# A change to a kernel

A Trainium2 kernel in Tile. Each change is traced through the code before it is run; then its result is given, and at the end why.

## The inputs

From the reference program:

~~~python
D_MODEL = 1024
BATCH = 1
SEQ = 512
DEPTH = 2
GRID_W = 64
CTX_LEN = 256
EPS = 1e-6
LN_EPS = 64e-5
MIX_W = D_MODEL
CHUNK = 128
A_GROUPS = 4
A_WIDTH = MIX_W // 2
A_GDIM = A_WIDTH // A_GROUPS
B_HEAD = 64
B_WIDTH = MIX_W // 2
B_HEADS = B_WIDTH // B_HEAD
DECAY_LORA = 64
AAA_LORA = 64
GATE_LORA = 128
C_WIDTH = MIX_W
C_HEADS = 4
C_HEAD = C_WIDTH // C_HEADS
QKV_BLOCK = 4
C_CHUNK = 128
D_FF = 2816
N_EVEN = (DEPTH + 1) // 2
N_ODD = DEPTH // 2
AB_IN = 2 * A_WIDTH + 3 * B_WIDTH + 2 * DECAY_LORA + 2 * AAA_LORA + GATE_LORA
C_IN = 2 * C_WIDTH + 4 * C_HEADS
kernel_name = 'hybrid_gmlp_rwkv7_mlstm_dit_block'
_first_inputs = setup_inputs
_narrow_inputs = setup_inputs
~~~

The reference program's inputs, by name, type and shape:

~~~text
x: float32 [1, 512, 1024]
c: float32 [1, 1024]
ctx: float32 [1, 256, 1024]
c_ctx: float32 [1024]
ada_w: float32 [2, 1024, 6144]
ada_b: float32 [2, 6144]
norm_mix_pre: float32 [2, 1024]
norm_mix_post: float32 [2, 1024]
norm_ffn_pre: float32 [2, 1024]
norm_ffn_post: float32 [2, 1024]
ffn_up: float32 [2, 1024, 5632]
ffn_conv: float32 [2, 3, 3, 2816]
ffn_conv_b: float32 [2, 2816]
ffn_down: float32 [2, 2816, 1024]
ab_w_in: float32 [1, 1024, 2944]
ab_w_out: float32 [1, 1024, 1024]
a_ws: float32 [1, 4, 128, 128]
a_bs: float32 [1, 4, 128]
a_gv: float32 [1, 4, 128]
b_shift: float32 [1, 3, 1536]
b_w0: float32 [1, 2, 512]
b_w_up: float32 [1, 2, 64, 512]
b_a0: float32 [1, 2, 512]
b_a_up: float32 [1, 2, 64, 512]
b_g_up: float32 [1, 128, 512]
b_kk: float32 [1, 512]
b_ka: float32 [1, 512]
b_rk: float32 [1, 8, 64]
b_ln_g: float32 [1, 8, 64]
b_ln_b: float32 [1, 8, 64]
c_w_in: float32 [1, 1024, 2064]
c_w_out: float32 [1, 1024, 1024]
c_conv: float32 [1, 3, 1024]
c_conv_b: float32 [1, 1024]
c_wq: float32 [1, 256, 4, 4]
c_wk: float32 [1, 256, 4, 4]
c_wv: float32 [1, 256, 4, 4]
c_bi: float32 [1, 2, 4]
c_bf: float32 [1, 2, 4]
c_norm: float32 [1, 4, 256]
c_skip: float32 [1, 1024]
~~~

## The kernel

This version passes the check below. Parts that the changes do not touch are left out, as marked.

~~~python
import math
from contextlib import ExitStack, nullcontext
import numpy as np
import concourse.bass as bass
import concourse.tile as tile
from concourse import mybir
F32 = mybir.dt.float32
F32R = mybir.dt.float32r
AF = mybir.ActivationFunctionType
ALU = mybir.AluOpType
PSUM = bass.MemoryType.PSUM
DRAM = bass.MemoryType.DRAM
P = 128
D = 1024
KT = 8
T = 768
TC = 256
# ... lines 18 to 29 left out
PC = _Cols()
# ... lines 31 to 54 left out
for _n in ("ident", "maskA", "B64", "Cen"):
    CC.add(_n, 128)
CC.add("qmask", 32)
def build(tc, *args, **kw):
    with ExitStack() as ctx:
        _build(ctx, tc, *args, **kw)
def _build(ctx, tc, xall, par, cst, ada_w, ada_t, w_in, w_out, ffn_up, ffn_down, lora, wsT, a_bs, c_in, c_gate, c_out, mneg, parf, parm, out):
    nc = tc.nc
    cp = ctx.enter_context(tc.tile_pool(name="const", bufs=1))
    dr = ctx.enter_context(tc.tile_pool(name="dram", bufs=1, space=DRAM))
    sm = ctx.enter_context(tc.tile_pool(name="small", bufs=1))
    pp = ctx.enter_context(tc.tile_pool(name="psum", bufs=1, space=PSUM))
    turn = {}
    def bank(name, role):
        turn[role] = turn.get(role, -1) + 1
        return pp.tile([P, 512], F32, tag=role[turn[role] % len(role)], name=name)
    par_s = cp.tile([P, PC.n], F32, name="par_s")
    nc.scalar.dma_start(par_s, par)
# ... lines 73 to 80 left out
    ident = cc("ident")
# ... lines 82 to 85 left out
    class strm:
        pool, rawp, raw, hi, lo = None, None, 2, 2, 2
        sub = nc.vector
    def load_raw(src, name, pool=None, w=1024):
        raw = (pool or strm.rawp).tile([P, 1024], F32, tag="raw", name=f"raw_{name}", bufs=strm.raw)[:, :w]
        nc.sync.dma_start(raw if len(src.shape) == 2 else raw.rearrange("p (a t) -> p a t", t=src.shape[-1]), src)
        return raw
    def load_w(src, name, pool=None, bufs=2, rawp=None, fine=False):
        raw = load_raw(src, name, rawp)
        pool, nh, nl = (pool, bufs, bufs) if pool else (strm.pool, strm.hi, strm.lo)
        hi = pool.tile([P, 1024], F32R, tag="hi", name=f"hi_{name}", bufs=nh)
        lo = pool.tile([P, 1024], F32R, tag="lo", name=f"lo_{name}", bufs=nl)
        for c in (slice(0, 1024),) if not fine else (slice(0, 512), slice(512, 1024)):
            nc.scalar.activation(hi[:, c], raw[:, c], AF.Copy)
            strm.sub.tensor_tensor(lo[:, c], raw[:, c], hi[:, c].bitcast(F32), ALU.subtract)
        return hi, lo
    def split(h, hi, lo):
        nc.vector.tensor_copy(hi, h)
        nc.vector.tensor_tensor(lo, h, hi.bitcast(F32), ALU.subtract)
    mm = nc.tensor.matmul
    V = nc.vector
    A = nc.scalar
    G = nc.gpsimd
    silu = cp.tile([P, KT, 32], F32, name="silu")
    nc.vector.memset(silu, 0.0)
    nc.scalar.activation(silu[:, :, 0], pc("cvec", 0, 8), AF.Silu)
    nc.scalar.activation(silu[:, :, 1], pc("cctx", 0, 8), AF.Silu)
# ... lines 113 to 124 stand in the diff
                    nc.tensor.matmul(pb[32 * q:32 * q + 32, :], silu[:, kt, :],
# ... lines 126 to 132 stand in the diff
            nc.tensor.transpose(pt[:, j * 128:j * 128 + 32 * m], sb[:32 * m, j * 128:(j + 1) * 128], ident[:32 * m, :32 * m])
        o = PC.at["ada_b0"][0]
        for cnd in range(2):
            V.tensor_tensor(mod[0][:, cnd, g * 16:g * 16 + 4 * m].rearrange("p (q j) -> p q j", q=m),
                            pt.rearrange("p (j q r) -> p q j r", j=4, q=4)[:, :m, :, cnd],
                            par_s[:, o + g * 16:o + g * 16 + 4 * m].rearrange("p (q j) -> p q j", q=m), ALU.add)
    srow = dr.tile([16, P], F32, name="srow")
    def silu_rows(role):
        t = sm.tile([P, 2, KT], F32, tag="srt", name="srt")
        V.tensor_copy(t, silu[:, :, 0:2].rearrange("p k c -> p c k"))
        pt = bank("srp", role)
        nc.tensor.transpose(pt[0:16, 0:P], t.rearrange("p c k -> p (c k)"), ident)
# ... lines 145 to 147 left out
    def ada_sums(rows, place):
        sb = []
        for q in range(4):
            sb.append(rows(q))
            nc.sync.dma_start(sb[q], srow.rearrange("(o r) p -> o (r p)", o=1)[:, q * 512:q * 512 + 512].to_broadcast([P, 512]))
        for i in range(56):
# ... lines 154 to 156 left out
            for h in range(2):
                raw = place(f"am{i}{h}", "raw")
                nc.sync.dma_start(raw, ada_t[i, :, h * 512:h * 512 + 512])
                for cnd in range(2):
                    V.scalar_tensor_tensor(place(f"aj{i}{h}{cnd}", "junk"), raw, 1.0, sb[cnd * 2 + h], ALU.mult, ALU.mult,
                                           accum_out=acc[:, cnd, h:h + 1])
                yield
            G.tensor_tensor(acc[:, :, 0], acc[:, :, 0], acc[:, :, 1], ALU.add)
            G.tensor_scalar(mod[l][:, :, c], acc[:, :, 0], par_s[:, o:o + 1], None, ALU.add)
# ... lines 166 to 174 left out
    def rstd_of(a, b, name):
        r = sm.tile([P, 1], F32, tag="rstd", name=f"rstd_{name}", bufs=6)
        G.tensor_scalar(r, a, b, EPS, ALU.add, ALU.add)
        G.tensor_tensor(r, r, eps_t[:, 2:3], ALU.pow)
# ... lines 179 to 184 left out
    def norm_T(l, which, xt, hT, pool, scaled, t0, nt, cnd, role):
# ... lines 186 to 188 left out
        xs = []
        for i in range(t0, t0 + nt):
            q = []
            for hf in range(2):
                q.append(sm.tile([P, 1], F32, tag="sq", name=f"sn_{l}{which}{i}{hf}", bufs=12))
# ... lines 194 to 196 left out
            xs.append(scaled(i))
            for hf in range(2):
                c = slice(hf * 512, hf * 512 + 512)
                V.tensor_scalar(xs[-1][:, c], xt[i][:, c], r, None, ALU.mult)
        w = nt * 128
        for kt in range(KT):
            pt = bank(f"nT_{l}{which}{t0}{kt}", role)
            for i in range(nt):
                nc.tensor.transpose(pt[:, i * 128:(i + 1) * 128], xs[i][:, kt * 128:(kt + 1) * 128], ident)
            h = pool.tile([P, 512], F32, tag="hf", name=f"hf_{l}{which}{t0}{kt}", bufs=2)
            A.activation(h[:, :w], pt[:, :w], AF.Identity, scale=g[:, cnd, kt:kt + 1],
                         bias=mod[l][:, cnd, sh * 8 + kt:sh * 8 + kt + 1])
            split(h[:, :w], hh[:, kt], hl[:, kt])
    def proj_pass(unit, hT, name, role, g):
        wh = unit[0].rearrange("p (k c) -> p k c", k=KT)
        wl = unit[1].rearrange("p (k c) -> p k c", k=KT)
        p = bank(f"{'pc' if g else 'pl'}_{name}", role)[:, :(TL, TC)[g]]
        hh, hl = hT[2 * g:2 * g + 2]
        for kt in range(KT):
            mm(p, wh[:, kt, :], hh[:, kt], start=(kt == 0), stop=False)
            mm(p, wh[:, kt, :], hl[:, kt], start=False, stop=False)
            mm(p, wl[:, kt, :], hh[:, kt], start=False, stop=(kt == KT - 1))
# ... lines 219 to 221 left out
    def h_tiles(pool, name, ctx_too=True):
        return [(pool[tg] if isinstance(pool, dict) else pool).tile([P, KT, w], F32R, tag=f"{tg}_{hl}", name=f"{name}_{tg}{hl}")
                for tg, w in (("lat", TL), ("ctx", TC))[:2 if ctx_too else 1] for hl in ("hi", "lo")]
    def conv3(dst, src, w0, w1, w2, n, bias=None):
        if bias is None:
# ... lines 227 to 230 left out
        nc.vector.scalar_tensor_tensor(dst[:, 0:n - 1], src[:, 1:n], w2, dst[:, 0:n - 1], ALU.mult, ALU.add)
    mixd = dr.tile([8, P, T], F32, name="mixd")
    def woven(*gens):
        live = [[g[0], 0, g[1], g[2] if len(g) > 2 else 0.0] for g in gens]
        while live:
            k = min(range(len(live)), key=lambda j: live[j][3] + (1 - live[j][3]) * (live[j][1] + 0.5) / live[j][2])
# ... lines 237 to 242 left out
    def weave(*gens):
        for _ in woven(*gens):
            pass
    def part_of(g, n):
        for _ in range(n):
            next(g)
            yield
    def run(gen):
        for _ in gen:
            pass
    grow = [dr.tile([4, D], F32, name=f"grow{l}") for l in range(2)]
    def gate_rows(l, which, role):
# ... lines 255 to 259 left out
        pt = bank(f"ggt{l}{which}", role)
        nc.tensor.transpose(pt[0:16, 0:P], gg.rearrange("p a b -> p (a b)"), ident)
# ... lines 262 to 264 left out
    with ExitStack() as lx:
        keep = lx.enter_context(tc.tile_pool(name="keep0", bufs=1))
        sgd = keep.tile([P, T], F32, name="sgd")
        tx = ExitStack()
        wkT = tx.enter_context(tc.tile_pool(name="inv0", bufs=1, side="right"))
        rx = ExitStack()
        wkR = rx.enter_context(tc.tile_pool(name="strm0", bufs=1, side="right"))
        hx = ExitStack()
        hp = hx.enter_context(tc.tile_pool(name="hT0", bufs=1, side="right"))
        hT = h_tiles(hp, "h0")
        strm.pool, strm.rawp, strm.sub = wkR, wkR, nc.gpsimd
        with ExitStack() as nx:
            npool = nx.enter_context(tc.tile_pool(name="nrm0", bufs=1))
# ... lines 278 to 282 left out
            for _ in range(KT):
                next(ag)
            xT = npool.tile([P, KT, T], F32, name="xT0")
            for (t0, nt, c0) in ((2, 4, 0), (0, 2, TL)):
# ... lines 287 to 294 left out
                for kt in range(KT):
                    pt = bank(f"nT_00{t0}{kt}", "243501")
                    for i in range(nt):
                        nc.tensor.transpose(pt[:, i * 128:(i + 1) * 128], xt[t0 + i][:, kt * 128:(kt + 1) * 128], ident)
                    (A.copy if kt % 2 else V.tensor_copy)(xT[:, kt, c0:c0 + w], pt[:, :w])
# ... lines 300 to 303 left out
            for (cnd, c0, w) in ((0, 0, TL), (1, TL, TC)):
                hh, hl = hT[2 * cnd:2 * cnd + 2]
                for kt in range(KT):
                    h = xT[:, kt, c0:c0 + w]
                    sc, sh = gsc[(0, 0)][:, cnd, kt:kt + 1], mod[0][:, cnd, kt:kt + 1]
                    A.activation(hh[:, kt], h, AF.Identity, scale=sc, bias=sh)
                    V.tensor_scalar(h, h, sc, sh, ALU.mult, ALU.add)
# ... lines 311 to 317 stand in the diff
        nc.scalar.dma_start(lw, lora[:, 0:1024])
        wsT_s = wkR.tile([P, 512], F32, name="wsT_s")
        scm = wkP.tile([P, T], F32, name="scm")
        G.memset(scm, 1.0)
        G.memset(scm.rearrange("p (c t) -> p c t", t=64)[:, :, 0:1], 0.0)
        hw0 = wkP.tile([P, 16], F32, name="hw0")
        V.tensor_scalar(hw0[:, 0:8], pc("w0", 0, 8), 0.5, None, ALU.mult)
# ... lines 325 to 329 left out
        maskA = cc("maskA")
# ... lines 331 to 333 left out
        prbank = lambda name: bank(name, "2435")
        def unit(col, name):
            return proj_cm(load_w(w_in[col], f"win{col}"), hT, name, "01")
        def lora_in(i, dst, fn, sc):
            pl, pcx = lps[i] if i < 2 else unit(20 + i, f"lora{i}")
            A.activation(dst[:, 0:TC], pcx, fn, scale=sc)
            A.activation(dst[:, TC:T], pl, fn, scale=sc)
        def conv_tile(col, pool, tag, name, bufs=1):
            pl, pcx = unit(col, name)
            y = pool.tile([P, T], F32, tag=tag, name=name, bufs=bufs)
            ci = col - 8
            for (a, n, src) in ((0, TC, pcx), (TC, TL, pl)):
                conv3(y[:, a:a + n], src, pc("shift0", ci), pc("shift1", ci), pc("shift2", ci), n)
            return y
        def bcast_mm(lhsT, rhs, name, bk):
            pb = bk(f"{name}b")
            mm(pb[:, :TC], lhsT, rhs[:, 0:TC], start=True, stop=True)
            pa = bk(f"{name}a")
            mm(pa, lhsT, rhs[:, TC:T], start=True, stop=True)
            return ((slice(0, TC), pb[:, :TC]), (slice(TC, T), pa))
# ... lines 354 to 360 stand in the diff
        def set_part(ct, k):
            o = 0
            for kk_, n in SET:
                if kk_ == k:
                    return setd[ct][:, o:o + n]
                o += n
        c3 = lambda t: t.rearrange("p (c t) -> p c t", t=64)
        def prep_e(ct, kT, rT):
            s = st[ct]
            W = lambda tag, name: wkP.tile([P, T], F32, tag=tag, name=f"{name}{ct}", bufs=TMP if tag == "tmp" else 1)
            sq = W("tmp", "sq")
            A.activation(sq, kT, AF.Square, scale=pc("kk", ct))
            rn = W("tmp", "rn")
# ... lines 374 to 377 left out
            kk = W("kk", "kk")
            V.scalar_tensor_tensor(kk, kT, pc("kk", ct), rn, ALU.mult, ALU.mult)
            kkh = W("kkh", "kkh")
            A.activation(kkh, kk, AF.Copy, scale=-0.5)
            yield
            kds = s["bv"]
            RBv = s["RB"].rearrange("p (u a t) -> p u a t", a=2, t=64)
            LBv = s["LB"].rearrange("p (u a t) -> p u a t", a=2, t=64)
            for d in range(2):
                n = f"{ct}_{d}"
                r0 = 64 * d
                def up(wofs, src, nm):
                    w = lw[r0:r0 + 64, wofs + ct * 128:wofs + ct * 128 + 128]
                    pb = prbank(f"{nm}b{n}")
                    mm(pb[:, :TC], w, src[r0:r0 + 64, 0:TC], start=True, stop=True)
                    pa = prbank(f"{nm}a{n}")
                    mm(pa, w, src[r0:r0 + 64, TC:T], start=True, stop=True)
# ... lines 395 to 397 left out
                sg = W("tmp", f"sg{d}_")
# ... lines 399 to 402 left out
                a = W("tmp", f"a{d}_")
# ... lines 404 to 407 left out
                cs = W("tmp", f"cs{d}_")
                V.tensor_tensor_scan(cs, scm, sg, 0.0, ALU.mult, ALU.add)
                Pe = wkP.tile([P, 12, 65], F32, tag="Pe", name=f"Pe{n}", bufs=2)
                G.memset(Pe[:, :, 0:1], 1.0)
                A.activation(Pe[:, :, 1:65], c3(cs), AF.Exp, scale=-0.5 * EH)
                Pi = W("tmp", f"Pi{d}_")
                A.activation(Pi, cs, AF.Exp, scale=0.5 * EH)
                G.tensor_copy(s["PL"][:, d * 12:d * 12 + 12], Pe[:, :, 64])
                yield
                rb, lb = RBv[:, d * 12:d * 12 + 12], LBv[:, d * 12:d * 12 + 12]
                V.tensor_tensor(rb[:, :, 0, :], c3(rev(kk, d)), Pe[:, :, 0:64], ALU.mult)
# ... lines 419 to 429 stand in the diff
                    G.tensor_tensor(kds, kds, rev(a, 1), ALU.add)
                yield
# ... lines 432 to 440 stand in the diff
            RBv = s["RB"].rearrange("p (u a t) -> p u a t", a=2, t=64)
            LBv = s["LB"].rearrange("p (u a t) -> p u a t", a=2, t=64)
            NF = wkT.tile([P, 2, 32, 32], F32, tag="NF", name=f"NF{ct}")
            G.memset(NF[:, 0, 24:32, :], 0.0)
            for g8 in range(3):
# ... lines 446 to 453 stand in the diff
                    cpy = e.copy if e is A else e.tensor_copy
                    cpy(NF[b0:b0 + 32, :, us, :].rearrange("p a u t -> p u a t"),
                        p3[b0:b0 + 32].rearrange("p u (a t) -> p u a t", a=2))
# ... lines 457 to 465 stand in the diff
            NF = s["NF"]
            Ai = wkT.tile([P, 32, 32], F32, tag="Ai", name=f"Ai{ct}")
            V.transpose(Ai, NF[:, 0].rearrange("p u t -> p t u"))
            On = wkT.tile([P, 24, 32], F32, tag="On", name=f"On{ct}")
            V.transpose(On, NF[:, 1, 0:24])
            Ti = wkT.tile([P, 32, 32], F32, tag="Ti", name=f"Ti{ct}")
            G.memset(Ti, 0.0)
            G.memset(Ti.rearrange("p a b -> p (a b)")[:, 0:1024:33], 1.0)
            for s_ in range(31):
                m = 31 - s_
                for e, tag, c0, c1 in ((V, "fs", 0, min(s_ + 1, SPLIT)), (G, "fg", SPLIT, s_ + 1)):
                    w = c1 - c0
# ... lines 478 to 480 left out
                    tpv = tp[:, :m * w].rearrange("p (a b) -> p a b", b=w)
                    e.tensor_tensor(tpv, Ai[:, s_ + 1:32, s_:s_ + 1].to_broadcast([P, m, w]),
                                    Ti[:, s_:s_ + 1, c0:c1].to_broadcast([P, m, w]), ALU.mult)
                    e.tensor_tensor(Ti[:, s_ + 1:32, c0:c1], Ti[:, s_ + 1:32, c0:c1], tpv, ALU.add)
                if s_ % 3 == 2:
                    yield
            Td = wkT.tile([P, 32, 32], F32, tag="Ai", name=f"Td{ct}")
# ... lines 488 to 494 stand in the diff
                G.memset(TT[b0 + 32:b0 + 64, :, 0:32], 0.0)
                A.copy(TT[b0:b0 + 32, :, 0:32], tdu[b0:b0 + 32, 0:24, :])
                A.copy(TT[b0 + 32:b0 + 64, :, 32:64], tdu[b0 + 32:b0 + 64, 0:24, :])
            yield
            Wm = wkT.tile([P, 24, 32], F32, tag="Ai", name=f"Wm{ct}")
            for (u0, nu) in ((0, 16), (16, 8)):
                for b0 in (0, 64):
                    pw = prbank(f"w{ct}{u0}{b0}")
                    for k in range(nu):
                        mm(pw[b0:b0 + 32, k * 32:k * 32 + 32], On[b0 + 32:b0 + 64, u0 + k, :],
                           TT[b0 + 32:b0 + 64, u0 + k, 32:64], start=True, stop=True)
                    A.copy(Wm[b0:b0 + 32, u0:u0 + nu, :], pw[b0:b0 + 32, 0:nu * 32].rearrange("p (u t) -> p u t", t=32))
                yield
            for (u0, nu) in ((0, 16), (16, 8)):
                for b0 in (0, 64):
                    pw = prbank(f"t{ct}{u0}{b0}")
                    for k in range(nu):
                        mm(pw[b0:b0 + 32, k * 32:k * 32 + 32], Tn[b0:b0 + 32, :, u0 + k],
                           Wm[b0:b0 + 32, u0 + k, :], start=True, stop=True)
# ... lines 514 to 558 stand in the diff
            for i in range(12):
# ... lines 560 to 600 stand in the diff
                                mm(out(pb, 2, d, h), LT[:, 4 * d + j, h * 64:h * 64 + 64], W[:, 4 * d + j, h], start=True, stop=True)
                            Sn[k] = w2("S", k, n, 2)
                            for d in range(2):
                                pl = s["PL"][:, us[d]:us[d] + 1]
                                if i:
                                    V.scalar_tensor_tensor(Sn[k][:, d], reg(pb, 2)[:, d], pl, sp[k][:, d], ALU.mult, ALU.add)
# ... lines 607 to 619 stand in the diff
                S = Sn
                yield
        def finish(cts, y2, roles):
            cbank = [lambda name, r=r: bank(name, r) for r in roles]
            parts = (slice(0, TC), slice(TC, T))
            work = []
            for k, ct in enumerate(cts):
                y, yc = y2[:, k], late["p"].tile([P, T], F32, tag="ep", name=f"yc{ct}", bufs=2)
                work.append((ct, yc, y, cbank[k]))
# ... lines 629 to 637 left out
            for ct, yc, y, b in work:
# ... lines 639 to 641 left out
                for sl in parts:
                    V.scalar_tensor_tensor(yc[:, sl], yc[:, sl], pc("ln_b", ct), st[ct]["bv"][:, sl], ALU.add, ALU.add)
# ... lines 644 to 648 left out
        def sgu(g):
            role = "7" if g == 3 else "67"
            pl, pcx = unit(g, f"u{g}")
            ug = wkR.tile([P, T], F32, tag="ug", name=f"ug{g}", bufs=1)
            A.activation(ug[:, 0:TC], pcx, AF.Gelu_apprx_tanh)
            A.activation(ug[:, TC:T], pl, AF.Gelu_apprx_tanh)
            yield
            pl, pcx = unit(4 + g, f"vg{g}")
            vg = wkR.tile([P, T], F32, tag="vg", name=f"vg{g}", bufs=1)
            A.activation(vg[:, 0:TC], pcx, AF.Gelu_apprx_tanh)
            A.activation(vg[:, TC:T], pl, AF.Gelu_apprx_tanh)
            bsb = wkR.tile([P, P], F32, tag="bsb", name=f"bsb{g}")
            nc.sync.dma_start(bsb, a_bs[:, g * 128:g * 128 + 128].to_broadcast([P, P]))
            yield
            for (t0, nt) in ((0, 2), (2, 4)):
                pt = bank(f"vt{g}{t0}", role)
                for i in range(nt):
                    tk = t0 + i
                    nc.tensor.transpose(pt[:, i * 128:i * 128 + 128], vg[:, tk * 128:tk * 128 + 128], ident)
                vns = []
                for i in range(nt):
# ... lines 670 to 675 left out
                    vns.append(vn)
                pz = bank(f"pz{g}{t0}", role)
                for i in range(nt):
                    mm(pz[:, i * 128:i * 128 + 128], vns[i], wsT_s[:, g * 128:g * 128 + 128], start=True, stop=True)
# ... lines 680 to 682 left out
                V.scalar_tensor_tensor(o.rearrange("p (a q) -> p a q", q=128),
                                       pz[:, 0:w].rearrange("p (a q) -> p a q", q=128), pc("a_gv", g),
                                       bsb.unsqueeze(1).to_broadcast([P, nt, 128]),
# ... lines 686 to 689 left out
        def ada_job(jobs, pool, rawb, *how):
            for g in jobs:
                yield from ada_gen(g, pool, "7", rawb, *how)
        def kr(ct):
            st[ct] = {}
            for c0, tag in ((12, "kT"), (8, "rT")):
                st[ct][tag] = conv_tile(c0 + ct, wkP, tag, f"{tag}{ct}", 2)
                yield
        def v(ct):
            st[ct]["vT"] = conv_tile(16 + ct, wkS, "vT", f"vT{ct}")
# ... lines 700 to 703 left out
        def start_prep(ct):
            PLt = keep.tile([P, 24], F32, name=f"PL{ct}")
            st[ct]["PL"] = PLt
            for k, n in SET:
                if k not in ("vT", "TT"):
                    st[ct][k] = wkS.tile([P, n], F32, tag=k, name=f"{k}{ct}")
            return prep_e(ct, st[ct]["kT"], st[ct]["rT"])
        TMP = 5
# ... lines 712 to 718 left out
        def part(n):
            for _ in range(n):
                next(SG)
                yield
        NA = (4, 6, 6)
        run(kr(0))
        weave((start_prep(0), 8), (chained(v(0), kr(1), part(0)), 3 + 0))
        run(prep_n(0))
        for ct in range(3):
            n = NA[ct]
            weave((prep_t(ct, prbank), 13, 0.0), (chained(start_prep(ct + 1), prep_n(ct + 1)), 9 + 3, 0.0),
                  (chained(v(ct + 1), *([kr(ct + 2)] if ct < 2 else []), part(n)), 3 + n, 0.0))
        run(SG)
# ... lines 732 to 769 stand in the diff
            tx.close()
            late["p"] = lx.enter_context(tc.tile_pool(name="late0", bufs=1))
            late["lwg"] = late["p"].tile([P, 512], F32, name="lwg")
            nc.scalar.dma_start(late["lwg"], lora[:, 1024:1536])
        def preps(cts, g):
            for ct in cts:
                if g == 0:
# ... lines 777 to 788 stand in the diff
            if b < 5:
                kk_, gg_ = blocks[b + 1]
                todo.append((preps(pairs[kk_], gg_), 10))
            if b == 0:
                todo.append((inverse(), 13))
            elif b < 3:
                todo.append((part_of(ada, 8), 8))
            elif b == 3:
                for ct in range(2):
                    load_bv(ct)
                F01 = finish((0, 1), ys[0], ("7", "7"))
                todo.append((part_of(F01, 5), 5))
            elif b == 4:
                todo.append((F01, 6))
            weave(*todo)
            if b == 2:
                ys.append(late["p"].tile([P, 2, T], F32, name="y23"))
                C.append(chains(pairs[1], ys[1]))
                run(ada)
                gate_rows(0, 0, "7")
                scale_vec(0, 1)
            if b == 4:
                load_bv(2)
        run(finish((2, 3), ys[1], ("2367", "4501")))
    def gate_bcast(l, which, cnd, pool, name):
        gb = gbp.tile([P, D], F32, tag="gb", name=f"gb_{name}")
        r = which * 2 + cnd
        nc.sync.dma_start(gb, grow[l][r:r + 1, :].to_broadcast([P, D]))
        return gb
    def post(o, gb, xin, xout, pool, name, dst=None):
        sq = []
        for hf in range(2):
            q = sm.tile([P, 1], F32, tag="sq", name=f"sq_{name}{hf}", bufs=12)
            j = pool.tile([P, 512], F32, tag="cv", name=f"jk_{name}{hf}", bufs=3)
            A.activation(j, o[hf], AF.Square, scale=1.0 / 32, accum_out=q)
            sq.append(q)
        r = rstd_of(sq[0], sq[1], f"p_{name}")
        for hf in range(2):
# ... lines 827 to 830 left out
            if dst is not None:
                nc.sync.dma_start(dst[:, sl], xout[:, sl])
    def down(tiles, role, kord, weight, lhs, name, tail, done):
        o = {i: [bank(f"o{name}{i}{hf}", role) for hf in range(2)] for i in tiles}
        def step(i, k, w, lh, halves=(0, 1)):
            for hf in halves:
# ... lines 837 to 839 left out
                hi, lo = lh[0][:, j * 128:j * 128 + 128], lh[1][:, j * 128:j * 128 + 128]
                mm(o[i][hf], hi, w[0][:, c], start=f, stop=False)
                mm(o[i][hf], hi, w[1][:, c], start=False, stop=False)
                mm(o[i][hf], lo, w[0][:, c], start=False, stop=e)
# ... lines 844 to 854 left out
    def ffn(l, xt, hT, ctx_too, after, final=None, beneath=None):
        with ExitStack() as fx:
            hidp = fx.enter_context(tc.tile_pool(name=f"fhid{l}", bufs=1))
# ... lines 858 to 860 left out
            sp = fx.enter_context(tc.tile_pool(name=f"fs{l}", bufs=1))
            fill = beneath(sp) if beneath else None
            for j in range(NH):
                strm.sub = V
                ua = load_w(ffn_up[l, j], f"fa{l}{j}")
                strm.sub = G if beneath else V
# ... lines 867 to 873 left out
                cv = sp.tile([P, TL], F32, tag="cv", name=f"cv{l}{j}", bufs=3)
# ... lines 875 to 877 left out
                for ky in range(3):
                    for kx in range(3):
# ... lines 880 to 883 left out
                        c0, c1 = max(0, -dx), 64 - max(0, dx)
                        dv = dst[:, r0:r1, c0:c1]
                        V.scalar_tensor_tensor(dv, src[:, r0 + dy:r1 + dy, c0 + dx:c1 + dx], fw(ky * 3 + kx), dv,
# ... lines 887 to 889 left out
                if ctx_too:
                    cvc = sp.tile([P, TC], F32, tag="cvc", name=f"cvc{l}{j}", bufs=2)
# ... lines 892 to 894 left out
                for _ in range(5 if beneath else 0):
                    next(fill, None)
            strm.sub = V
            def group(cnd):
                tiles = (2, 3, 4, 5) if cnd == 0 else (0, 1)
                w = (TL, TC)[cnd]
                gb = gate_bcast(l, 1, cnd, sp, f"f{l}{cnd}")
                def lhs(k):
                    hi = sp.tile([P, 512], F32R, tag="hhi", name=f"hhi{l}{cnd}{k}", bufs=3)[:, :w]
                    lo = sp.tile([P, 512], F32R, tag="hlo", name=f"hlo{l}{cnd}{k}", bufs=3)[:, :w]
                    A.activation(hi, hid[cnd][:, k], AF.Copy)
                    V.tensor_tensor(lo, hid[cnd][:, k], hi.bitcast(F32), ALU.subtract)
                    return hi, lo
                def done(i, o):
                    post(o, gb, xt[i], xt[i], sp, f"f{l}{i}", final[(i - 2) * 128:(i - 1) * 128] if l else None)
                return down(tiles, "0246" if cnd else "02461357", list(range(NH)),
# ... lines 911 to 918 left out
            if ctx_too:
                g = group(1)
                run(part_of(g, 6))
                xs = hidp.tile([P, 4, D], F32, tag="hid0", name="xs_lat")
                after(sp, 0, lambda i: xs[:, i - 2])
                run(g)
                xc = hidp.tile([P, 2, D], F32, tag="hid1", name="xs_ctx")
                after(sp, 1, lambda i: xc[:, i])
    strm.sub, strm.hi, strm.lo = nc.vector, 3, 3
    xp = ctx.enter_context(tc.tile_pool(name="x", bufs=1))
    H = {tg: ctx.enter_context(tc.tile_pool(name=f"H{tg}", bufs=1, side="right")) for tg in ("lat", "ctx")}
    xcx = ExitStack()
    xcp = ctx.enter_context(tc.tile_pool(name="xc", bufs=1))
    xt = [(xcp if i < 2 else xp).tile([P, D], F32, name=f"x{i}") for i in range(6)]
    strm.pool = ctx.enter_context(tc.tile_pool(name="strm", bufs=1))
    gbp = ctx.enter_context(tc.tile_pool(name="gatebc", bufs=1))
    strm.rawp = ctx.enter_context(tc.tile_pool(name="strmr", bufs=1))
    with ExitStack() as ox:
        wrp = ox.enter_context(tc.tile_pool(name="worw", bufs=1))
        wp = [ox.enter_context(tc.tile_pool(name=f"wo{k}", bufs=1)) for k in range(KT)]
        op = ox.enter_context(tc.tile_pool(name="op0", bufs=1))
        aT = h_tiles(H, "a0")
        kord = [0, 1, 2, 3, 4, 5, 6, 7]
        W, gbs, xin = {}, {}, {}
        for k in kord:
            W[k] = load_w(w_out[k], f"wo{k}", wp[kord.index(k)], 1, wrp, True)
            m = load_raw(mixd[k, :, TC:T], f"mixl{k}", None, TL)
            A.copy(aT[0][:, k], m)
            V.tensor_tensor(aT[1][:, k], m, aT[0][:, k].bitcast(F32), ALU.subtract)
        for k in (0, 4):
            m = load_raw(mixd[k:k + 4, :, 0:TC].rearrange("k p t -> p k t"), f"mixc{k}").rearrange("p (k t) -> p k t", k=4)
            A.copy(aT[2][:, k:k + 4], m)
            V.tensor_tensor(aT[3][:, k:k + 4], m, aT[2][:, k:k + 4].bitcast(F32), ALU.subtract)
        def group(tiles, cnd, role):
# ... lines 953 to 957 left out
            return down(tiles, role, kord, lambda k: W[k], lambda k: [aT[2 * cnd + e][:, k] for e in range(2)],
# ... lines 959 to 963 left out
        wspare = lambda n, i: wp[n // 2].tile([P, D], F32, tag=("hi", "lo")[n % 2], name=f"xs0{i}")
# ... lines 965 to 967 left out
    xd = dr.tile([4, P, D], F32, name="xd")
# ... lines 969 to 977 left out
    def beneath(pool):
        def rows(q):
            return pool.tile([P, 512], F32, tag=("hhi", "hf")[q // 2], name=f"srb{q}", bufs=3 - q // 2)
        def place(name, kind):
            return pool.tile([P, 512], F32, tag=("hhi", "hlo")[kind == "raw"], name=name, bufs=3)
        return ada_sums(rows, place)
    ffn(0, xt, hT, True, to_layer1, None, beneath)
    xcx.close()
    hT = hT1
    with ExitStack() as ox:
        with ExitStack() as lx:
            pk = lx.enter_context(tc.tile_pool(name="pers1", bufs=1))
            wk = lx.enter_context(tc.tile_pool(name="wk1", bufs=1))
# ... lines 991 to 998 left out
            nmd = dr.tile([R, TL], F32, name="nmd")
            csd = dr.tile([R, 6], F32, name="csd")
            gx = ExitStack()
            rw = gx.enter_context(tc.tile_pool(name="rows", bufs=1, side="right"))
            cols = {}
            def gates():
                rn = rw.tile([R, 4, T], F32, name="rn")
                u = load_w(c_gate, "cgate")
                pl, pcx = proj_cm(u, hT, "gates", "01")
# ... lines 1008 to 1010 left out
                for dst, p0, bcol in ((li, 0, "c_bi"), (lf, 64, "c_bf")):
                    for d in range(2):
                        q = slice(32 * d, 32 * d + 32)
                        pq = slice(p0 + 32 * d, p0 + 32 * d + 32)
                        for (a, b, src) in ((0, TC, pcx), (TC, T, pl)):
# ... lines 1016 to 1090 left out
            def front(h):
# ... lines 1092 to 1094 left out
                for k2 in range(2):
                    ct = 2 * h + k2
                    u = load_w(c_in[ct], f"cin{ct}")
                    pl, pcx = proj_cm(u, hT, f"xm{ct}", "016")
# ... lines 1099 to 1110 left out
                for k2 in range(2):
                    ct = 2 * h + k2
                    u = load_w(c_in[8 + ct], f"cin{8 + ct}")
                    pl, _ = proj_cm(u, hT, f"z{ct}", "016", False)
# ... lines 1115 to 1119 left out
            def qkv(h):
# ... lines 1121 to 1123 left out
                vt = wk.tile([P, 6, 258], F32, tag="vtok", name=f"vtok{h}")
# ... lines 1125 to 1156 left out
            def back(h):
                qT, kT, kt_, vt = qk[h]
# ... lines 1159 to 1216 left out
            def head_out(h):
# ... lines 1218 to 1224 left out
                for k2 in range(2):
# ... lines 1226 to 1229 left out
                    xs = xcs[k2][0][:, TC:T]
# ... lines 1231 to 1248 left out
        with tc.tile_pool(name="op1", bufs=1) as op2:
# ... lines 1250 to 1260 left out
def host_pack(inputs):
    f = {k: np.asarray(v) for k, v in inputs.items()}
    par = np.zeros((P, PC.n), np.float32)
    def put(name, v, cols=PC, dst=par):
# ... lines 1265 to 1316 left out
    return dict(
        xall=np.concatenate([f["ctx"][0], f["x"][0]], 0).reshape(6, P, D),
        par=par, cst=cst,
# ... lines 1320 to 1333 left out
def kernel(**inputs):
# ... lines 1335 to 1339 left out
    for name, a in packed.items():
        a = np.ascontiguousarray(a)
        arrays[f"in_{name}_dram"] = a
        args.append(nc.dram_tensor(f"in_{name}_dram", a.shape, mybir.dt.from_np(a.dtype), kind="ExternalInput").ap())
# ... lines 1344 to 1348 left out
~~~

## The check

Each version is built for the chip and then run in the instruction-level simulator with its race detector on. The run must end, and the outputs must be finite and agree with the reference within bounds. A version can fail by a data race, a semaphore race, a deadlock, NaN or inf, wrong values, a read of memory that it has not written, or a refusal by the build. The simulator fills memory that was never written with NaN and refuses most reads of bytes that still belong to an earlier tile. Tile gives a tile its slot at its first write; tiles of one tag take their slots in the order in which the code first writes them, while other ready work may be reordered; a deadlock over slots is found when the kernel is built.

## Change 1, to the kernel above

~~~diff
--- before.py
+++ after.py
@@ -113,12 +113,13 @@
     mod = [cp.tile([P, 2, 48], F32, name=f"mod{l}") for l in range(2)]
     def ada_gen(g, pool, tag, rawb, cols=1024, rtag="araw", width=None):
         n = min(2048, 5120 - g * 2048)
+        width, cols = width or cols, min(cols, n)
         m = n // 512
         pb = bank(f"ada_{g}", tag)
         for kt in range(KT):
             for c0 in range(0, n, cols):
                 pl = pool[(c0 // cols) % len(pool)] if isinstance(pool, list) else pool
-                raw = pl.tile([P, width or cols], F32, tag=rtag, name=f"ada{g}{kt}{c0}", bufs=rawb)[:, :cols]
+                raw = pl.tile([P, width], F32, tag=rtag, name=f"ada{g}{kt}{c0}", bufs=rawb)[:, :cols]
                 nc.sync.dma_start(raw, ada_w[kt, :, g * 2048 + c0:g * 2048 + c0 + cols])
                 for q2 in range(cols // 512):
                     q = c0 // 512 + q2
@@ -126,7 +127,7 @@
                                      raw[:, q2 * 512:(q2 + 1) * 512],
                                      start=(kt == 0), stop=(kt == KT - 1))
             yield
-        sb = (pool[0] if isinstance(pool, list) else pool).tile([P, width or 512], F32, tag=rtag, name=f"adasb_{g}", bufs=rawb)[:, :512]
+        sb = (pool[0] if isinstance(pool, list) else pool).tile([P, width], F32, tag=rtag, name=f"adasb_{g}", bufs=rawb)[:, :512]
         V.tensor_copy(sb[:32 * m], pb[:32 * m])
         pt = bank(f"adat_{g}", tag)
         for j in range(4):
@@ -311,7 +312,8 @@
                     V.tensor_tensor(hl[:, kt], h, hh[:, kt].bitcast(F32), ALU.subtract)
                 for i in range(2):
                     lps[i].append(proj_pass(lw01[i], hT, f"lora{i}", "0167", cnd))
-        wkS = lx.enter_context(tc.tile_pool(name="set3", bufs=1))
+        sx = ExitStack()
+        wkS = sx.enter_context(tc.tile_pool(name="set3", bufs=1))
         ex = ExitStack()
         wkP = ex.enter_context(tc.tile_pool(name="prep0", bufs=1, side="right"))
         lw = wkP.tile([P, 1024], F32, name="lw")
@@ -354,7 +356,7 @@
         def rev(ap, d):
             return ap[:, ::-1] if d else ap
         st = {}
-        setd = [dr.tile([P, 9216], F32, name=f"setd{ct}") for ct in range(3)]
+        setd = [dr.tile([P, 9216], F32, name=f"setd{ct}") for ct in range(4)]
         SET = (("RB", 3072), ("LB", 3072), ("TT", 1536), ("vT", T), ("bv", T))
         def set_tiles(pool, ct):
             return {k: pool.tile([P, n], F32, tag=k, name=f"{k}{ct}", bufs=1) for k, n in SET}
@@ -419,11 +421,11 @@
                 bt = W("tmp", f"bt{d}_")
                 V.scalar_tensor_tensor(bt, a, 1.0, rev(kkh, d), ALU.add, ALU.mult)
                 A.activation(a, a, AF.Identity, scale=hka[:, ct:ct + 1], bias=hka[:, 4 + ct:5 + ct])
-                V.tensor_tensor(lb[:, :, 0, :], c3(bt), c3(Pi), ALU.mult)
+                V.tensor_tensor(lb[:, :, d, :], c3(bt), c3(Pi), ALU.mult)
                 yield
                 V.tensor_tensor(rb[:, :, 1, :], c3(rev(rT, d)), Pe[:, :, 1:65], ALU.mult)
                 V.tensor_tensor(a, a, rev(kT, d), ALU.mult)
-                V.tensor_tensor(lb[:, :, 1, :], c3(a), c3(Pi), ALU.mult)
+                V.tensor_tensor(lb[:, :, 1 - d, :], c3(a), c3(Pi), ALU.mult)
                 if d == 0:
                     A.copy(kds, a)
                 else:
@@ -432,9 +434,8 @@
             V.scalar_tensor_tensor(kds, rT, pc("rk", ct), kds, ALU.mult, ALU.mult)
             for sl, pb in bcast_mm(B64, kds, f"bon{ct}", prbank):
                 V.tensor_tensor(kds[:, sl], pb, s["vT"][:, sl], ALU.mult)
-            if ct < 3:
-                for k in ("vT", "bv"):
-                    nc.sync.dma_start(set_part(ct, k), s[k])
+            for k in ("vT", "bv"):
+                nc.sync.dma_start(set_part(ct, k), s[k])
             yield
         def prep_n(ct):
             s = st[ct]
@@ -446,8 +447,8 @@
                 px, py = bank(f"nx{ct}{g8}", "23"), bank(f"ny{ct}{g8}", "45")
                 for k in range(8):
                     u = g8 * 8 + k
-                    mm(px[0:64, k * 64:k * 64 + 64], LBv[0:64, u, 0, :], RBv[0:64, u, 0, :], start=True, stop=True)
-                    mm(py[64:128, k * 64:k * 64 + 64], LBv[64:128, u, 0, :], RBv[64:128, u, 0, :], start=True, stop=True)
+                    mm(px[0:64, k * 64:k * 64 + 64], LBv[0:64, u, u // 12, :], RBv[0:64, u, 0, :], start=True, stop=True)
+                    mm(py[64:128, k * 64:k * 64 + 64], LBv[64:128, u, u // 12, :], RBv[64:128, u, 0, :], start=True, stop=True)
                 us = slice(g8 * 8, g8 * 8 + 8)
                 for (pp, b0, e) in ((px, 0, A), (py, 64, V)):
                     p3 = pp.rearrange("p (u t) -> p u t", t=64)
@@ -457,9 +458,8 @@
                     cpy(NF[b0 + 32:b0 + 64, 0, us], p3[b0 + 32:b0 + 64, :, 32:64])
                     (cpy, A.copy)[K2](NF[b0 + 32:b0 + 64, 1, us], p3[b0:b0 + 32, :, 32:64])
                 yield
-            if ct < 3:
-                for k in ("RB", "LB"):
-                    nc.sync.dma_start(set_part(ct, k), s[k])
+            for k in ("RB", "LB"):
+                nc.sync.dma_start(set_part(ct, k), s[k])
             s["NF"] = NF
         def prep_t(ct, prbank):
             s = st[ct]
@@ -488,7 +488,7 @@
             Tn = wkT.tile([P, 32, 32], F32, tag="Tn", name=f"Tn{ct}")
             V.transpose(Td, Ti)
             V.transpose(Tn, Ti.rearrange("p t s -> p s t"))
-            s["TT"] = wkS.tile([P, 1536], F32, tag="TT", name=f"TT{ct}")
+            s["TT"] = ch.tile([P, 1536], F32, name="TT3") if ct == 3 else wkS.tile([P, 1536], F32, tag="TT", name=f"TT{ct}")
             TT = c3(s["TT"])
             tdu = Td.rearrange("p t u -> p u t")
             for b0 in (0, 64):
@@ -514,45 +514,38 @@
                     V.tensor_copy(TT[b0:b0 + 32, u0:u0 + nu, 32:64],
                                   pw[b0:b0 + 32, 0:nu * 32].rearrange("p (u t) -> p u t", t=32))
                 yield
-            if ct < 2:
-                nc.sync.dma_start(set_part(ct, "TT"), s["TT"])
+            nc.sync.dma_start(set_part(ct, "TT"), s["TT"])
         crit = lambda n: tc.high_priority(offset=n) if n else nullcontext()
         hsl = (slice(0, 64), slice(64, 128))
         def prep_g(ct, g):
             s = st[ct]
             n = f"{ct}{g}"
-            rb, lb = s["rb"][g], s["lb"][g]
-            AZ = ch.tile([P, 2, 8, 128], F32, tag="AZ", name=f"AZ{n}", bufs=4)
-            for d in range(2):
-                xs = [bank(f"az{n}{d}{h}", "01") for h in range(2)]
-                for j in range(4):
-                    for h in range(2):
-                        mm(xs[h][:, j * 128:j * 128 + 128], lb(d, j)[hsl[h]], rb(d, j)[hsl[h]], start=True, stop=True)
-                for h in range(2):
-                    V.tensor_tensor(AZ[:, h, 4 * d:4 * d + 4], xs[h].rearrange("p (u t) -> p u t", t=128),
-                                    maskA.unsqueeze(1).to_broadcast([P, 4, 128]), ALU.mult)
-                yield
+            lb, rb, _, W = s["io"][g]
+            AZ = ch.tile([P, 8, 2, 128], F32, tag="AZ", name=f"AZ{n}", bufs=4)
             LT = ch.tile([P, 8, 128], F32, tag="LT", name=f"LT{n}", bufs=4)
-            W = ch.tile([P, 8, 2, 64], F32, tag="W", name=f"W{n}", bufs=4)
-            Q0 = ch.tile([P, 8, 64], F32, tag="Q0", name=f"Q0{n}", bufs=4)
             for d in range(2):
                 x = bank(f"lt{n}{d}", "01")
                 for j in range(4):
-                    nc.tensor.transpose(x[:, j * 128:j * 128 + 128], lb(d, j), ident)
+                    nc.tensor.transpose(x[:, j * 128:j * 128 + 128], lb[:, d, j], ident)
                 A.copy(LT[:, 4 * d:4 * d + 4], x.rearrange("p (u t) -> p u t", t=128))
-                x = bank(f"vt{n}{d}", "01")
-                for j in range(4):
-                    c = (4 * g + j + 8 * d) % 12 * 64
-                    nc.tensor.transpose(x[:, j * 128:j * 128 + 128], s["vp"][d][:, c:c + 128], ident)
-                A.copy(W[64:128, 4 * d:4 * d + 4], x[64:128].rearrange("p (u h t) -> p u h t", h=2, t=64))
-                yield
-            x = bank(f"q0{n}", "01")
-            for k in range(8):
-                for h in range(2):
-                    mm(x[hsl[h], k * 64:k * 64 + 64], AZ[64:128, h, k, 0:64], W[64:128, k, h], start=True, stop=True)
-            A.copy(Q0, x.rearrange("p (u t) -> p u t", t=64))
-            s["g"][g] = AZ, LT, W, Q0
+            x = bank(f"vt{n}", "01")
+            for j in range(4):
+                nc.tensor.transpose(x[:, j * 128:j * 128 + 128], s["v2"][:, (4 * g + j) * 128:(4 * g + j) * 128 + 128], ident)
+            for d in range(2):
+                A.copy(W[hsl[1 - d], 4 * d:4 * d + 4], x[hsl[1 - d]].rearrange("p (u h t) -> p u h t", h=2, t=64))
             yield
+            for d in range(2):
+                for j0 in (0, 2):
+                    x = bank(f"az{n}{d}{j0}", "01")
+                    for j in (j0, j0 + 1):
+                        for h in range(2):
+                            for c in range(2):
+                                o = ((j - j0) * 2 + h) * 128
+                                mm(x[hsl[c], o:o + 128], lb[:, d, j, c * 64:c * 64 + 64], rb[:, d, j, h], start=True, stop=True)
+                    V.tensor_tensor(AZ[:, 4 * d + j0:4 * d + j0 + 2], x.rearrange("p (u h t) -> p u h t", h=2, t=128),
+                                    maskZ[:, d:d + 1].unsqueeze(1).to_broadcast([P, 2, 2, 128]), ALU.mult)
+                    yield
+            s["g"][g] = AZ, LT
         def chains(cts, y2):
             dh = [(d, h) for d in range(2) for h in range(2)]
             S = [None, None]
@@ -560,41 +553,39 @@
                 g, j = divmod(i, 4)
                 us = (i, 12 + (8 + i) % 12)
                 cks = (i, 11 - (8 + i) % 12)
+                lo, hi = min(cks), max(cks)
+                pos = lambda d: int(cks[d] == hi)
                 lane = []
                 for k, ct in enumerate(cts):
                     s = st[ct]
-                    n = f"{ct}_{i}"
-                    lane.append((k, s, n, *s["g"][g], bank(f"c{n}", "24"[k]), bank(f"e{n}", "3"), bank(f"y{n}", "56"[k])))
-                lo, hi = min(cks), max(cks)
+                    lane.append((k, s, f"{ct}_{i}", *s["g"][g], *s["io"][g][1:], bank(f"c{ct}_{i}", ("23", "45")[k])))
                 rv = lambda ap, d: ap[:, ::-1] if d else ap
                 reg = lambda b, q: b[:, q * 128:q * 128 + 128].rearrange("p (d t) -> p d t", d=2)
-                out = lambda b, q, d, h, r=None: b[hsl[h if r is None else r], q * 128 + d * 64:q * 128 + d * 64 + 64]
+                out = lambda b, q, d, r: b[hsl[r], q * 128 + d * 64:q * 128 + d * 64 + 64]
                 w2 = lambda tag, k, n, bufs=1: ch.tile([P, 2, 64], F32, tag=f"{tag}{k}", name=f"{tag}{n}", bufs=bufs)
-                qs, sp = [None, None], [None, None]
-                for k, s, n, AZ, LT, W, Q0, pb, pe, py in lane:
+                qs, sp, Sn = [None, None], [None, None], [None, None]
+                for k, s, n, AZ, LT, rb, tt, W, pb in lane:
                     with crit(CR):
+                        for d, h in dh:
+                            mm(out(pb, 0, d, h), AZ[:, 4 * d + j, h, 0:64], W[:, 4 * d + j, h], start=not d, stop=not i, skip_group_check=True)
                         if i:
                             for d, h in dh:
-                                mm(out(pb, 0, d, h), s["rb"][g](d, j)[hsl[h], 0:64], S[k][hsl[h], d], start=True, stop=True)
-                            qs[k] = w2("Qs", k, n)
-                            V.tensor_tensor(qs[k], reg(pb, 0), Q0[:, j:8:4], ALU.add)
-                            for d, h in dh:
-                                mm(out(py, 0, int(cks[d] == hi), h), S[k][hsl[h], d], rv(s["rb"][g](d, j)[hsl[h], 64:128], d),
-                                   start=not d, stop=False, skip_group_check=True)
+                                mm(out(pb, 0, d, h), rb[:, d, j, h, 0:64], S[k][:, d], start=False, stop=True, skip_group_check=True)
+                        qs[k] = w2("Qs", k, n)
+                        A.copy(qs[k], reg(pb, 0))
                         if 0 < i < 11:
                             sp[k] = w2("SP", k, n)
                             G.tensor_tensor(sp[k], S[k], s["PL"][:, us[0]:us[1] + 1:us[1] - us[0]].unsqueeze(2).to_broadcast([P, 2, 64]), ALU.mult)
                 yield
-                for k, s, n, AZ, LT, W, Q0, pb, pe, py in lane:
+                for k, s, n, AZ, LT, rb, tt, W, pb in lane:
                     with crit(CR):
-                        for d, h in dh:
-                            mm(out((pb, pe)[h], 1, d, 0), s["tt"][g](d, j)[hsl[h]],
-                               qs[k][hsl[h], d] if i else Q0[hsl[h], 4 * d + j], start=True, stop=True)
-                        A.copy(W[0:64, j:8:4, 0], reg(pb, 1)[0:64])
-                        V.tensor_copy(W[0:64, j:8:4, 1], reg(pe, 1)[0:64])
-                yield
-                Sn = [None, None]
-                for k, s, n, AZ, LT, W, Q0, pb, pe, py in lane:
+                        for h in range(2):
+                            for d in range(2):
+                                mm(out(pb, 1, h, d), tt[:, d, j, h], qs[k][:, d], start=True, stop=True)
+                        A.copy(W[0:64, j], reg(pb, 1)[0:64])
+                        V.tensor_copy(W[64:128, 4 + j], reg(pb, 1)[64:128])
+                yield
+                for k, s, n, AZ, LT, rb, tt, W, pb in lane:
                     if i < 11:
                         with crit(CR):
                             for d, h in dh:
@@ -607,13 +598,15 @@
                                 else:
                                     V.tensor_scalar(Sn[k][:, d], reg(pb, 2)[:, d], pl, None, ALU.mult)
                 yield
-                first = i < 2 or 4 <= i < 8
-                for k, s, n, AZ, LT, W, Q0, pb, pe, py in lane:
+                for k, s, n, AZ, LT, rb, tt, W, pb in lane:
+                    py = bank(f"y{n}", "6")
                     for d, h in dh:
-                        mm(out(py, 0, int(cks[d] == hi), h), W[:, 4 * d + j, h], rv(AZ[:, h, 4 * d + j, 64:128], d),
-                           start=not i, stop=True, skip_group_check=True)
+                        mm(out(py, 0, pos(d), h), W[:, 4 * d + j, h], rv(AZ[:, 4 * d + j, h, 64:128], d), start=not d, stop=not i, skip_group_check=True)
+                    if i:
+                        for d, h in dh:
+                            mm(out(py, 0, pos(d), h), S[k][:, d], rv(rb[:, d, j, h, 64:128], d), start=False, stop=True, skip_group_check=True)
                     yv = c3(y2[:, k])[:, lo:hi + 1:hi - lo]
-                    if first:
+                    if i < 2 or 4 <= i < 8:
                         A.copy(yv, reg(py, 0))
                     else:
                         V.tensor_tensor(yv, reg(py, 0), yv, ALU.add)
@@ -732,38 +725,52 @@
         ex.close()
         hx.close()
         rx.close()
+        sx.close()
         T3 = prep_t(3, lambda name: bank(name, "7"))
         ch = lx.enter_context(tc.tile_pool(name="chain0", bufs=1))
-        nc.sync.dma_start(set_part(2, "TT"), st[2]["TT"])
+        ys = [ch.tile([P, 2, T], F32, name="y01")]
         CR = 60
+        IO = {}
+        for par in (1, 0):
+            for k in range(2):
+                IO[k, par] = (ch.tile([P, 2, 4, 2, 128], F32, name=f"rbp{k}{par}"), ch.tile([P, 2, 4, 2, 64], F32, name=f"ttp{k}{par}"),
+                              ch.tile([P, 8, 2, 64], F32, name=f"W{k}{par}"))
+        maskZ = ch.tile([P, 2, 128], F32, name="maskZ")
+        for d in range(2):
+            G.tensor_copy(maskZ[:, d], maskA)
+            G.memset(maskZ[hsl[d], d, 0:64], 0.0)
+        for par in range(2):
+            for k in range(2):
+                for t in IO[k, par]:
+                    (V if k else G).memset(t, 0.0)
         def load_v(ct):
-            vp = [ch.tile([P, 64 + T], F32, tag=f"vp{d}", name=f"vp{ct}{d}", bufs=2) for d in range(2)]
+            v2 = ch.tile([P, 2 * T], F32, tag="v2", name=f"v2{ct}", bufs=2)
+            vv = v2.rearrange("p (u d t) -> p u d t", d=2, t=64)
+            nc.sync.dma_start(vv[:, :, 1], c3(set_part(ct, "vT")))
+            for a, b in ((0, 4), (4, 12)):
+                G.tensor_copy(vv[:, a:b, 0], vv[:, a:b, 1][:, ::-1, ::-1])
+            st[ct]["v2"] = v2
+        def load_g(ct, g):
+            lb = ch.tile([P, 2, 4, 128], F32, tag="LB", name=f"LB{ct}{g}", bufs=2)
+            rb, tt, W = IO[ct % 2, (ct // 2 * 3 + g) % 2]
             for d in range(2):
-                G.memset(vp[d][:, 0:64], 0.0)
-            if ct < 3:
-                nc.sync.dma_start(vp[0][:, 64:], set_part(ct, "vT"))
-            else:
-                G.tensor_copy(vp[0][:, 64:], st[3]["vT"])
-            G.tensor_copy(vp[1][:, 64:], vp[0][:, 64:][:, ::-1])
-            st[ct]["vp"] = vp
-        def load_g(ct, g):
-            s = st[ct]
-            for k, key, w in (("lb", "LB", 128), ("rb", "RB", 128), ("tt", "TT", 64)):
-                if ct == 3:
-                    f = lambda d, j, key=key, w=w: s[key].rearrange("p (u t) -> p u t", t=w)[:, (4 * g if d == 0 else 12 + (8 + 4 * g) % 12) + j]
-                else:
-                    t = ch.tile([P, 2, 4, w], F32, tag=key, name=f"{key}{ct}{g}", bufs=LBN if key == "LB" else 4)
-                    for d in range(2):
-                        u0 = 4 * g if d == 0 else 12 + (8 + 4 * g) % 12
-                        nc.sync.dma_start(t[:, d], set_part(ct, key).rearrange("p (u t) -> p u t", t=w)[:, u0:u0 + 4])
-                    f = lambda d, j, t=t: t[:, d, j]
-                s.setdefault(k, {})[g] = f
-            s.setdefault("g", {})
+                u0 = 4 * g if d == 0 else 12 + (8 + 4 * g) % 12
+                part = lambda key, w: set_part(ct, key).rearrange("p (u t) -> p u t", t=w)[:, u0:u0 + 4]
+                nc.sync.dma_start(lb[:, d], part("LB", 128))
+                for h in range(2):
+                    nc.sync.dma_start(rb[hsl[h], d, :, h], part("RB", 128)[hsl[h]])
+            st[ct].setdefault("io", {})[g] = lb, rb, tt, W
+            st[ct].setdefault("g", {})
+        def load_t(ct, g):
+            tt = st[ct]["io"][g][2]
+            for d in range(2):
+                u0 = 4 * g if d == 0 else 12 + (8 + 4 * g) % 12
+                for h in range(2):
+                    nc.sync.dma_start(tt[hsl[h], d, :, h], set_part(ct, "TT").rearrange("p (u t) -> p u t", t=64)[hsl[h], u0:u0 + 4])
         def load_bv(ct):
             t = late["p"].tile([P, T], F32, tag="bv", name=f"bvr{ct}", bufs=2)
             nc.sync.dma_start(t, set_part(ct, "bv"))
             st[ct]["bv"] = t
-        LBN = 2
         late = {}
         def inverse():
             yield from T3
@@ -777,12 +784,12 @@
                     load_v(ct)
                 load_g(ct, g)
             for ct in cts:
+                load_t(ct, g)
                 yield from prep_g(ct, g)
-        ys = [ch.tile([P, 2, T], F32, name="y01")]
         pairs = ((0, 1), (2, 3))
         C = [chains(pairs[0], ys[0])]
         blocks = [(k, g) for k in range(2) for g in range(3)]
-        ada = ada_job([1, 2], ch, 2, 1024)
+        ada = ada_job([1, 2], ch, 2, 2048)
         run(preps(pairs[0], 0))
         for b, (k, g) in enumerate(blocks):
             todo = [(part_of(C[k], 16), 16)]
~~~

### Trace

1. The hunks, in order:
- `ada_gen`: `width` and `cols` are normalised, and the raw and `sb` tiles both become `width` wide (tag `rtag`).
- `wkS` (pool `set3`) moves from `lx` to a new stack `sx`.
- `setd` grows from 3 to 4 DRAM tiles.
- `prep_e`: the two LB halves go to slots `d` and `1 - d`. vT and bv are stored for every ct.
- `prep_n`: LB is read at `u // 12`. RB and LB are stored for every ct.
- `prep_t`: TT of ct 3 comes from `ch`, and TT is stored for every ct.
- `prep_g`: banks "01", tiles AZ `[P,8,2,128]` and LT. W is now persistent and Q0 is gone.
- `chains`: banks "23", "45" and "6", with full K=128 operands.
- After `rx.close()`: `sx.close()`, the IO tiles, `maskZ`, `load_v`, `load_g`, `load_t`. `ys` moves, and the ada job width becomes 2048.

2. `ada_gen`. With `cols=1024` from `ada_job([1, 2], ch, 2, 2048)`, is any slice out of range? The fifth argument's position goes through `*how` to `cols`, so cols=2048. For g=1, n=2048, `cols=min(2048,2048)` and `width=2048`. `raw[:, :2048]` feeds four matmuls, q=0..3. For g=2, n=1024, cols=1024 and width stays 2048, so `[:, :1024]` fits and q is 0 and 1. `sb` takes `[:, :512]` of 2048. Widths agree within the tag. This closes.

3. LB slots. For d=0, bt goes to slot 0 and the key part to slot 1. For d=1, bt goes to slot 1 and the key part to slot 0. `prep_n` reads `u // 12`: u=0 and u=11 give 0, u=12 and u=23 give 1. That is bt each time, as before, and both slots are written for each d.

4. v2. `vv[:, :, 1]` holds the chunks forward. `vv[:, a:b, 0]` is the doubly reversed copy. Position 0 gets chunk 3, position 3 gets chunk 0, position 4 gets chunk 11 and position 11 gets chunk 4. In `chains`, `cks[1] = 11 - (8 + i) % 12` gives 3 at i=0, 11 at i=4 and 4 at i=11. The maps match. After the transpose, rows 0:64 are the reversed values and rows 64:128 the forward ones. `W[hsl[1 - d], ...]` takes 64:128 for d=0 and 0:64 for d=1, so the free half `hsl[d]` is left for the solve.

5. AZ. A bank holds 2 j × 2 h × 128 = 512 columns. Rows `hsl[c]` come from `lb[:, d, j, c * 64:c * 64 + 64]`, so the LB slot again selects the half. `rb[:, d, j, h]` holds only the rows of head h. Who writes the other rows? `(V if k else G).memset(t, 0.0)` covers every IO tile and the DMAs write only `hsl[h]`, so zeros persist. `maskZ` zeroes `hsl[d]` in columns 0:64, so the value half alone enters the first product. Whether both row halves of `maskA` are alike rests on left-out host lines, which cannot be judged.

6. PSUM group in region 0 of `pb`, at i=0. The order is (0,0), (0,1), (1,0), (1,1) with `start=not d`. The (0,0) matmul clears the bits of quadrants 0 and 1, and (0,1) those of quadrants 2 and 3. The d=1 matmuls find clear bits at columns 64:128 and overwrite. At i=5 the S products follow with `start=False` and add, because the bits are set and no start lies between. Regions 1 and 2 then start single matmuls; region 0's group is complete by then. The Trainium skill's PSUM page warns only against a start clearing a group still open, and none is open here. `py` follows the same pattern, and its `pos(d)` halves are distinct columns.

7. The solve. `out(pb, 1, h, d)` puts d in rows `hsl[d]` and h in columns. `reg(pb, 1)[0:64]` is `[64, 2, 64]`, matching `W[0:64, j]`. Rows 64:128 match `W[64:128, 4 + j]`. ScalarE and VectorE then read disjoint quadrants. This closes.

8. IO parity. `(ct // 2 * 3 + g) % 2` runs 0,1,0,1,0,1 over blocks 0 to 5. While block b computes, `preps` fills block b+1 in the other parity. The last user of that parity is block b-1, written earlier in the program. `load_t(3, 0)` is issued at b=2, and the ct 3 TT store comes from `inverse()` at b=0. This closes.

9. The early close of `set3`. Which tiles of `wkS` are still named after `sx.close()`? They are RB, LB, vT, TT and bv.
- RB and LB: `load_g` reads only `set_part`.
- vT: `load_v` reads `set_part`.
- TT: ct 3 uses `ch.tile`. For ct 2, `prep_t` stores it before the close.
- NF lives in `wkT`, closed only after T3.
- bv: `start_prep(3)` makes `st[3]["bv"]` from `wkS`.

10. Is `st[3]["bv"]` replaced before its read? `load_bv` does `st[ct]["bv"] = t`. Its calls are `for ct in range(2): load_bv(ct)` at b=3 and `load_bv(2)` at b=4. Neither covers ct 3, and the diff does not touch them. The store to `setd[3]` happens, but no printed line loads it back. Then `run(finish((2, 3), ys[1], ...))` reaches `st[ct]["bv"][:, sl]` with ct=3, which still names the tile of the closed pool. Before the change `wkS` stayed open on `lx`, so that read was sound.

11. Do those bytes get a new owner? `chain0` opens right after `sx.close()`, on the same side above `keep0`. `set3` was 36864 bytes per partition (9216 fp32). In `ch`, `y01` is 6144 bytes and the four IO triples are 16384 bytes each, so 65536 in all. That alone covers the whole old pool, the bv part included.

12. How does this surface? A tile's release depends on all its accessors, so the release of bv3 waits for the read in `finish((2, 3))`. That read is an add onto `yc`, computed from `ys[1]`, which pair (2, 3) produces in `chains`. Those chains use IO, W, AZ and the other `ch` tiles. The `ch` tiles over bv3's bytes cannot get their place until the release. So the release waits for `finish`, `finish` for the chains, and the chains for the release. Were the release instead fixed at the close, the same read would meet bytes owned by a `chain0` tile, which is the stale-tile refusal.

13. Remaining places. The loop name `par` hides the parameter after `par_s` is loaded, and no printed later line reads the parameter. The DMA views in `load_g` keep partitions in dim 0 (`rb[hsl[h], d, :, h]`). GpSimd touches only SBUF in the new copies. The total space cannot be formed from the printed lines.

14. Weighing. The arithmetic rewrite closes at each place followed. The one certain fault is the ct 3 bv read through the closed `set3` pool, present on every schedule. By the release rule it is a cycle over memory found when the kernel is built. A stale read is the second possibility. The forecast is a deadlock.

Verdict before the run: it deadlocks (chance of passing: 5 in 100).

### Result

The version deadlocked.

~~~text
DeadlockException: Deadlock detected!
  line 1352, in kernel: with tile.TileContext(nc) as tc:
~~~

## Trying a fix

Steps 10 to 12 found it: `st[3]["bv"]` stays in closed `set3`, under `chain0`. The DeadlockException at line 1352, `with tile.TileContext(nc) as tc:`, names no tile, but fits that cycle. The read in `finish((2, 3))` needs a reload from `setd[3]`, as ct 2 has.

~~~diff
--- before.py
+++ after.py
@@ -816,5 +816,6 @@
                 scale_vec(0, 1)
             if b == 4:
-                load_bv(2)
+                for ct in (2, 3):
+                    load_bv(ct)
         run(finish((2, 3), ys[1], ("2367", "4501")))
     def gate_bcast(l, which, cnd, pool, name):
~~~

`prep_e` already stores bv for ct 3, and the old tile's last use is then that store, before the close. Tag `bv` has two buffers; tiles 2 and 3 follow tiles 0 and 1, whose reads end with F01 in the weave of b=4. No byte is added. The risk is what the deadlock hid: values resting on the left-out mask. A pass is the likelier result. Chance of passing: 82 in 100.

The patched version passed the check.

The run confirms that rebinding ct 3's `bv` removes the deadlock; the patched version was not run on a chip. The patch cures the fault and gives up no overlap and no part of the change. "under `chain0`" is stated as fact in the cause; no line prints that placement, so it is only likely. The code shows no other place to mend.

## Why change 1 failed

The deciding rule comes from the description of the language: the release of a tile depends on all its accessors. A read written after `sx.close()` therefore still holds the bytes, and new tiles that need them wait. Before the change `wkS` was entered on `lx`, which stays open through `finish`, so no `ch` tile could be laid over `st[3]["bv"]`.

On a chip. The build stops while the instructions are being ordered, so no program exists and nothing reaches a chip.

The trace in hindsight. Steps 9 to 12 decided it: the surviving reader was found, the absent reload of ct 3 named and the cycle closed.

Step 2 opens falsely with "With `cols=1024` from `ada_job([1, 2], ch, 2, 2048)`"; `cols` is 2048 there, and 1024 only after the minimum for g=2. The step's own next sentence has it right.

Step 6 is false where it says that the PSUM page "warns only against a start clearing a group still open". The Trainium skill's page "PSUM — Partial Sum Buffer" also warns of a group whose first matmul lacks the start. The d=1 matmuls are safe because the d=0 starts have cleared the bits of their quadrants.

The result favours a cycle found at the build over the stale-tile refusal that step 12 left open. The patched version settles, for the simulator, the mask doubt of step 5 and the space total of step 13. That bv3 lies under a `chain0` tile still rests on placement that no line prints.

To carry over. When a pool's lifetime is shortened and its tiles are spilled to DRAM, list every tile name still read after the close and check that each index has a reload that rebinds the name, not only a store. A read left on the old tile holds up, by default, every tile of a later pool laid over the closed pool's bytes, and it deadlocks where the read itself depends on that waiting work.
